# A change to a kernel

A Trainium2 kernel in raw Bass. Each change is traced through the code before it is run; then its result is given, and at the end why.

## The inputs

From the reference program:

~~~python
D_MODEL = 1024
BATCH = 1
SEQ = 512
DEPTH = 2
CHUNK = 64
N_META = 16
N_MIXERS = 2
D_FF = 4 * D_MODEL
EPS = 1e-6
M_HEADS = 8
M_DQK = D_MODEL // (2 * M_HEADS)
M_DV = D_MODEL // M_HEADS
M_QK = M_HEADS * M_DQK
M_V = M_HEADS * M_DV
M_IN = 2 * M_QK + 2 * M_V + 2 * M_HEADS
M_CHUNK = 64
A_HEADS = 8
A_DH = D_MODEL // (2 * A_HEADS)
A_DV = 2 * A_DH
Q_BLOCK = 128
SUBLN_EPS = 1e-5
N_MLSTM = (DEPTH + 1) // 2
N_DIFF = DEPTH // 2
kernel_name = "hybrid_mlstm_diffattn_stream_encoder"
_drawn_inputs = setup_inputs
def setup_inputs(seed: int = 0) -> dict:
    key = jax.random.key(seed)
    ks = jax.random.split(key, 16)
    nrm = jax.random.normal
    f32 = jnp.float32
    x = nrm(ks[0], (BATCH, SEQ, D_MODEL), f32)
    meta_tokens = nrm(ks[1], (N_META, D_MODEL), f32)
    norm_gains = 1.0 + 0.02 * nrm(ks[2], (DEPTH, 2, D_MODEL), f32)
    mlstm_w_in = nrm(ks[3], (N_MLSTM, D_MODEL, M_IN), f32) * D_MODEL ** -0.5
    ig_bias = 0.1 * nrm(ks[4], (N_MLSTM, M_HEADS), f32)
    fg_bias = jnp.linspace(3.0, 6.0, M_HEADS, dtype=f32)[None, :] + 0.1 * nrm(ks[5], (N_MLSTM, M_HEADS), f32)
    mlstm_b_gate = jnp.concatenate([ig_bias, fg_bias], axis=-1)
    mlstm_head_gain = 1.0 + 0.02 * nrm(ks[6], (N_MLSTM, M_V), f32)
    mlstm_w_out = nrm(ks[7], (N_MLSTM, M_V, D_MODEL), f32) * M_V ** -0.5
    diff_w_in = nrm(ks[8], (N_DIFF, D_MODEL, 3 * D_MODEL), f32) * D_MODEL ** -0.5
    diff_lambda = 0.1 * nrm(ks[9], (N_DIFF, 4, A_DH), f32)
    diff_head_gain = 1.0 + 0.02 * nrm(ks[10], (N_DIFF, A_HEADS * A_DV), f32)
    diff_w_out = nrm(ks[11], (N_DIFF, A_HEADS * A_DV, D_MODEL), f32) * (A_HEADS * A_DV) ** -0.5
    mlp_w_up = nrm(ks[12], (DEPTH, D_MODEL, D_FF), f32) * D_MODEL ** -0.5
    mlp_w_down = nrm(ks[13], (DEPTH, D_FF, D_MODEL), f32) * D_FF ** -0.5
    final_gain = 1.0 + 0.02 * nrm(ks[14], (D_MODEL,), f32)
    return {"x": x, "meta_tokens": meta_tokens, "norm_gains": norm_gains,
            "mlstm_w_in": mlstm_w_in, "mlstm_b_gate": mlstm_b_gate,
            "mlstm_head_gain": mlstm_head_gain, "mlstm_w_out": mlstm_w_out,
            "diff_w_in": diff_w_in, "diff_lambda": diff_lambda,
            "diff_head_gain": diff_head_gain, "diff_w_out": diff_w_out,
            "mlp_w_up": mlp_w_up, "mlp_w_down": mlp_w_down, "final_gain": final_gain}
def setup_inputs(seed=0):
    import zlib
    import numpy as np
    out = dict(_drawn_inputs(seed))
    spreads = {}
    factors = {'mlstm_head_gain': 5.08, 'diff_lambda': 8.0, 'diff_head_gain': 7.245, 'final_gain': 2.853}
    for name, (base, spread) in spreads.items():
        noise = np.random.default_rng([zlib.crc32(name.encode()), seed]).standard_normal(out[name].shape)
        drawn = base * np.exp(spread * noise) if base else spread * noise
        out[name] = __import__('jax').numpy.asarray(drawn.astype(out[name].dtype))
    for name, factor in factors.items():
        out[name] = (out[name] * factor).astype(out[name].dtype)
    return out
~~~

## The kernel

This version passes the check below. Parts that the changes do not touch are left out, as marked.

~~~python
from contextlib import ExitStack
import math
import concourse.bass as bass
from concourse import mybir
ALU = mybir.AluOpType
ACT = mybir.ActivationFunctionType
AX = mybir.AxisListType
F32 = mybir.dt.float32
F32R = mybir.dt.float32r
BF16 = mybir.dt.bfloat16
ds = bass.ds
P = 128
D = 1024
# ... lines 14 to 18 left out
FF = 4096
GROUPS = FF // D
# ... lines 21 to 37 left out
PLAIN = 2
DOWN_FROM = 5
PAIRS = 8 * GROUPS
def is_up(i):
    return 0 <= i < PAIRS and i % 8 < 4
def crossed(i):
    return is_up(i) and i >= PLAIN or crossed_down(i)
def crossed_down(i):
    return 0 <= i < PAIRS - 8 and i % 8 >= DOWN_FROM
def sent_down(i):
    return 0 <= i < PAIRS - 8 and i % 8 >= 4
def pe_order():
    for i in range(PAIRS):
        if not crossed(i):
# ... lines 52 to 62 stand in the diff
    return {x: n + 1 for n, x in enumerate(things)}
DONE = counted(pe_order())
READY = counted((i, e) for i in range(PAIRS) for e in (("A1", "S14", "S23", "A22") if crossed(i) else (0, 1)))
TAKEN = counted((i, m) for i in range(PAIRS) if not sent_down(i) for m in range(2))
SENT_OUT = counted((i, m) for i in range(PAIRS) if sent_down(i) for m in range(2))
RANK = counted(i for i in range(PAIRS) if crossed(i))
COPIED = counted((i, e) for i in range(PAIRS) if crossed(i) for e in ("P1", "P5", "U2"))
ADDED = counted((i, e) for i in range(PAIRS) if crossed(i) for e in ("C22", "C1"))
SENT = counted(i for i in range(PAIRS) if sent_down(i))
STEP = (counted(("gain_t", "meta_t0", "gate_mm", "u_t", "m_spread")) | counted(("hm_rd", "ym_hi", "ucol_rd"))
        | counted(("gain_rd", "ym_made", "gwh_done", "gw_ready", "ym_lo")))
FACTOR = 6
N_DONE, N_READY, N_TAKEN, N_OUT, N_CROSSED, N_COPIED, N_ADDED, N_SENT = (
    len(x) for x in (DONE, READY, TAKEN, SENT_OUT, RANK, COPIED, ADDED, SENT))
SLOT = {"A11": 0, "A12": 1, "S2": 2, "S3": 3, "S1": 4, "S4": 5, "A22": 6}
FORM = {"S1": 0, "S2": 1, "S3": 2, "A22": 3}
BLOCK_FORM = {"S2": 0, "S1": 1, "A22": 2, "S3": 3}
BLOCK_ORDER = ("S1", "S2", "S3", "A22")
BLOCK_MADE = {"S3": 1, "S1": 2, "S2": 3, "A22": 4}
BANK = {"A12": 0, "S1": 1, "S4": 1, "A11": 2, "S2": 2, "S3": 2, "A22": 2}
# ... lines 83 to 105 left out
TAIL = 4
# ... lines 107 to 109 left out
def in_tail(layer, i):
    return layer == 1 and i >= PAIRS - 2
def tail_count(first, part, j):
    return first + TAIL * part + j + 1
def tail_tokens(part):
    return slice(NMETA + XH * part, NMETA + XH * (part + 1))
# ... lines 116 to 118 left out
def wait(eng, sem, value):
    if not isinstance(value, int) or value > 0:
        eng.wait_ge(sem, value)
# ... lines 122 to 132 left out
def program(nc, a, out):
    with ExitStack() as ctx:
# ... lines 135 to 276 left out
        sqa_done, ah_done, a_ready = sems("sqa_done ah_done a_ready")
        m_raw = [sem(f"m_raw{i}") for i in range(RAW)]
        m_hi, m_lo, s_made, m_done, c_done, m_evac, m_out = sems("m_hi m_lo s_made m_done c_done m_evac m_out")
        yt_done, t_made, th_done, tl_done, p_copied = sems("yt_done t_made th_done tl_done p_copied")
        h_saved, h_back, b_made, b_hi, b_lo = sems("h_saved h_back b_made b_hi b_lo")
        h_sent = [sem(f"h_sent{m}") for m in range(2)]
        h_scaled, ms_rd, row_sum = sems("h_scaled ms_rd row_sum")
# ... lines 284 to 292 left out
        fore, aft = slice(0, 64), slice(64, 128)
# ... lines 294 to 324 left out
        def slots(i, m):
            return slice(20 * m, 20 * m + CB)
# ... lines 327 to 333 left out
        def pair_out(layer, i, m):
            b = bank_set(i) + 2 * m
            return ps[:, b:b + 2, 0:mlp_shape(layer)[1]] if crossed(i) else plain_out(layer, i, m)
        def pair_tokens(t, layer, i):
            return halves(t[:, mlp_shape(layer)[0]:T]) if crossed(i) or layer == 0 else t[:, NMETA:T]
# ... lines 339 to 344 left out
        def first_k(i):
            return slice(0, 4) if is_up(i) else slice(0, 8, 2)
        def second_k(i):
            return slice(4, 8) if is_up(i) else slice(1, 8, 2)
        def last_use(i, item):
            p = i - 2
            if crossed(p):
                return DONE[p, item]
            return DONE[p, 1 if item in ("S4", "A22") else 0]
        def last_plain_use(i, m):
            p = i - 2
            if crossed(p):
                return DONE[p, "A22" if m else "A12"]
            return DONE[p, m]
        def block_form(layer, name):
            t0, w = mlp_shape(layer)
            at = slice(t0 + w, T)
            return {"S1": yh[:, 0:4, at], "S2": yl[:, 0:4, at], "S3": ah[:, 0:8:2, at], "A22": al[:, 0:8:2, at]}[name]
        def form_count(layer, i, name):
            return 4 * ((GROUPS - 1) * layer + i // 8) + BLOCK_ORDER.index(name) + 1
# ... lines 365 to 367 left out
                return blocks_f[:, i % 8, 2 * m:2 * m + 2, 0:w]
            return halves(ab[m][:, t0:T])
        def sent_before(layer, i):
            return 16 * (N_SENT * layer + SENT[i] - 1)
# ... lines 372 to 377 stand in the diff
        def _(sp):
            def load_x(j):
                sp.dma_start(xin[:, :, 256 * j:256 * j + 256],
                             a["x"][0].rearrange("(i p) d -> p i d", p=P)[:, :, 256 * j:256 * j + 256]).then_inc(x_in[j], 16)
# ... lines 382 to 397 left out
            def head0(h, split):
                for j in range(3):
                    if split is not None:
                        sp.wait_ge(split_lo, split + j)
                    elif j > 0:
# ... lines 403 to 418 left out
            def mlp(layer):
                up = a["mlp_w_up"][layer]
                down = a["mlp_w_down"][layer].rearrange("(g k p) m -> g p k m", k=CB, p=P)
                for i in range(PAIRS):
# ... lines 423 to 425 left out
                    else:
                        sp.wait_ge(m_lo, layer * N_READY + READY[i - 2, "A22" if crossed(i - 2) else 1])
                    src = columns(up, g * D + 256 * j, 256) if is_up(i) else down[g, :, :, 256 * j:256 * j + 256]
# ... lines 429 to 451 left out
        def _(pool):
# ... lines 453 to 465 left out
            for c in range(1, CB - 1):
                pool.wait_ge(sq_done, c + 1)
                wait(pool, acc_done, c if c > 1 else 0)
# ... lines 469 to 481 left out
            def step0(hd, par, pair):
                n1, n2 = hd + 1, hd + 2
                if exists(n2):
                    wait(pool, dexp, n1)
# ... lines 486 to 494 left out
                if exists(n2):
# ... lines 496 to 500 left out
                    wait(pool, x_rd, n1)
# ... lines 502 to 506 left out
            def residuals(layer):
# ... lines 508 to 513 left out
                for i in range(PAIRS):
                    for m in range(2):
                        if not sent_down(i):
# ... lines 517 to 519 left out
                pool.wait_ge(m_done, N_DONE * layer + DONE[PAIRS - 9, "A22"])
                for m in range(2):
                    pool.wait_ge(h_sent[m], 16 * N_SENT * (layer + 1))
                for q in range(4):
                    if q > 0:
                        pool.wait_ge(m_done, N_DONE * layer + DONE[PAIRS - 9 + q, "A22"])
                    pool.dma_start(h[:, 2 * q:2 * q + 2, t0:T], h_sum[2 * q:2 * q + 2, :, t0:T].rearrange("k p t -> p k t")).then_inc(h_back, 16)
            residuals(0)
            pool.wait_ge(m_done, DONE[PAIRS - 5, "A22"])
# ... lines 529 to 558 left out
        def _(act):
            def copy(o, i, scale=1.0):
                return nc.scalar.activation(o, i, ACT.Copy, scale=scale)
            def split(u, k, layer):
# ... lines 563 to 565 left out
                wait(act, unit_done, u - RING + 1)
                copy(wh[:, k, :, :], raw[:, k // 2, :, P * (k % 2):P * (k % 2) + P]).then_inc(split_hi, 1)
            def split_unit(u, j, layer, head):
# ... lines 569 to 571 left out
                wait(act, unit_done, u - 2)
# ... lines 573 to 600 left out
            def square(c):
                wait(act, acc_done, c - 1)
# ... lines 603 to 626 left out
            def decays(n1, par, pair, between=None):
                wait(act, dsum_done, n1)
# ... lines 629 to 645 left out
            def step0(hd, par, pair):
                n1, nxt = hd + 1, exists(hd + 1)
                first = isinstance(hd, int) and hd < 0
                if exists(hd):
                    wait(act, pv_done, hd)
# ... lines 651 to 664 left out
                if exists(hd):
                    act.wait_ge(evac, hd * 3 + 3)
                    wait(act, w_done, hd)
# ... lines 668 to 675 left out
                if nxt:
                    act.wait_ge(evac, n1 * 3 + 1)
                    wait(act, s_done, hd)
# ... lines 679 to 688 left out
                if exists(hd):
                    act.wait_ge(pv_done, hd + 1)
                    wait(act, z_ready, hd)
                    wait(act, ssq_done, hd)
# ... lines 693 to 722 left out
                if nxt:
                    act.wait_ge(v_t, n1 + 1)
                    wait(act, pv_done, hd)
# ... lines 726 to 743 left out
            def out_product(layer, base, n, spans):
                for k in range(8):
                    if k < 4:
                        split(base + k + 4, k, layer)
                    elif k < 6:
# ... lines 749 to 758 left out
            def mlp(layer, spans):
# ... lines 760 to 763 left out
                def form_hi(i, group):
                    act.wait_ge(s_made, 4 * (ranks + RANK[i] - 1) + (3 if group == "S23" else 4))
                    act.wait_ge(m_done, items + last_use(i, "S3" if group == "S23" else "S4"))
                    rows = slice(8, 16) if group == "S23" else slice(16, 24)
                    copy(hi[1 - i % 2][:, rows, :], lof[1 - i % 2][:, rows, :]).then_inc(m_hi, 1)
                def natural_hi(i, both):
                    act.wait_ge(m_raw[i % 2], 16 * (PAIRS // 2 * layer + i // 2 + 1))
                    act.wait_ge(m_done, items + last_use(i, "A12" if both else "A22"))
# ... lines 772 to 775 left out
                def snap(i, what):
                    act.wait_ge(m_done, items + DONE[i, {"P1": "A11", "P5": "S1", "U2": "S2"}[what]])
                    if what == "P1":
                        if crossed(i - 1):
                            act.wait_ge(c_done, adds + ADDED[i - 1, "C1"])
                        elif i > PLAIN:
                            act.wait_ge(c_done, adds + ADDED[max(k for k in range(i) if crossed(k)), "C1"])
                        copy(pu[:, 0, 0:w], product_bank(layer, i, "A11")).then_inc(p_copied, 1)
                    elif what == "P5":
                        copy(p5[i % 2][:, 0:w], product_bank(layer, i, "S1")).then_inc(p_copied, 1)
                    else:
                        copy(pu[:, 1, 0:w], product_bank(layer, i, "S2")).then_inc(p_copied, 1)
                def positive(i, m):
                    if not crossed(i):
                        act.wait_ge(m_done, items + DONE[i, m])
                    else:
                        if m == 1:
                            act.wait_ge(m_done, items + DONE[i, "A22"])
                        act.wait_ge(c_done, adds + ADDED[i, "C22" if m else "C1"])
                    wait(act, ah_done, 8 * (4 * layer + i // 8) + 2 * (i % 8) + m - 1)
                    nc.scalar.activation(pair_tokens(tb[m], layer, i), pair_out(layer, i, m), ACT.Relu).then_inc(m_evac, 1)
                def squares(i, m):
                    k = 2 * (i % 8) + m
                    b = 8 * (4 * layer + i // 8) + k
                    if i > 0:
                        positive(i, m)
                    act.wait_ge(m_evac, layer * N_TAKEN + TAKEN[i, m])
                    wait(act, a_ready, b - 1)
                    if i == 0:
                        act.wait_ge(h_saved, 64 * (layer + 1))
                    elif i % 8 == 0:
                        act.wait_ge(m_done, items + DONE[i - 1, "A22"])
                    if i == PAIRS - 8:
                        act.wait_ge(h_sent[m], 16 * N_SENT * (layer + 1))
                    nc.scalar.activation(square_out(layer, i, m), halves(tb[m][:, t0:T]), ACT.Square).then_inc(sqa_done, 1)
                    nc.scalar.activation(ah[:, k, t0:T], tb[m][:, t0:T], ACT.Square).then_inc(ah_done, 1)
                def last_down(i, m):
# ... lines 813 to 816 left out
                    else:
                        wait(act, acc_done, 32 + k)
                        nc.scalar.activation(abuf[:, NMETA:T], h[:, k, NMETA:T], ACT.Square).then_inc(sq_done, 1)
                        copy(hg[:, k, :], h[:, k, NMETA:T], gains[:, 48 + k:49 + k]).then_inc(hg_done, 1)
                def send(i, m):
                    if not crossed(i):
                        act.wait_ge(m_done, items + DONE[i, m])
                    elif m == 0:
                        act.wait_ge(c_done, adds + ADDED[i, "C1"])
                    else:
                        act.wait_ge(m_done, items + DONE[i, "A22"])
                        act.wait_ge(c_done, adds + ADDED[i, "C22"])
# ... lines 829 to 835 stand in the diff
                def finish(i, m):
                    if sent_down(i):
                        send(i, m)
                    elif is_up(i):
                        squares(i, m)
                    elif i >= PAIRS - 4:
# ... lines 842 to 845 left out
                for i in range(PAIRS):
                    if i == 0:
                        plain_hi(layer, 1, 0)
                        plain_hi(layer, 1, 1)
                        norm_factor(norm, spans)
# ... lines 851 to 872 stand in the diff
                        form_hi(i + 1, "S14")
                    if crossed(i) and is_up(i) and not begins:
# ... lines 875 to 885 stand in the diff
                    elif 1 <= i < PAIRS - 1:
                        plain_hi(layer, i + 1, 1)
                    if sent_down(i) and i % 8 == DOWN_FROM - 1:
                        block_hi(i, "S1")
                        block_hi(i, "S2")
                    if not crossed(i) and not in_tail(layer, i):
                        if layer == 0 and i == PAIRS - 1:
                            act.wait_ge(m_done, DONE[i, 0])
# ... lines 894 to 900 stand in the diff
                            natural_hi(i + 2, True)
                        else:
                            plain_hi(layer, i + 2, 0)
                    elif layer == 0 and i == PAIRS - 1:
                        split_unit(U_IN1 + 1, 1, 1, 0)
                    if crossed(i):
                        finish(i, 0)
                        if crossed(i + 1):
# ... lines 909 to 919 left out
            def scores(n, i, c):
                act.wait_ge(max_done[c], n + 1)
                if c == 0:
                    wait(act, attn_rd, n - 1)
# ... lines 924 to 930 left out
            def turned(hd, n, i):
                act.wait_ge(at_t, n + 1)
                if i == 0:
                    wait(act, pv_done1, hd)
# ... lines 935 to 947 left out
            def step1(hd, par, pair):
# ... lines 949 to 976 left out
                if exists(hd - 1):
# ... lines 978 to 982 left out
                    wait(act, z_ready, hd + (HEADS - 1))
# ... lines 984 to 988 left out
                if exists(n1):
                    act.wait_ge(evac, n1 * 3 + (U_IN1 + 1))
                    wait(act, sc_done[1], hd * 4)
# ... lines 992 to 1007 left out
                elif exists(hd):
# ... lines 1009 to 1018 left out
                if exists(hd - 1):
                    act.wait_ge(ssq_done1, hd)
                    parts = (slice(0, X),) if exists(hd) else (slice(0, XH), slice(XH, X))
                    at = lambda c: slice(NMETA + c.start, NMETA + c.stop)
# ... lines 1023 to 1029 left out
                if exists(hd - 1) and not exists(hd):
                    for n in range(2):
                        cols = slice(XH * n, XH * (n + 1))
                        act.wait_ge(z_mul1, HEADS + n)
                        copy(ah[:, HEADS - 1, NMETA + XH * n:NMETA + XH * (n + 1)], zf[:, cols]).then_inc(zh_rd1, 1)
                elif exists(hd - 1) and not (isinstance(hd, int) and hd == HEADS - 1):
# ... lines 1036 to 1039 left out
            def tail_norm(j, part):
                k, cols = 4 + j, tail_tokens(part)
                act.wait_ge(m_evac, tail_count(2 * N_TAKEN - TAIL, part, j))
                act.wait_ge(acc_done, tail_count(36, part, j - 1) if j > 0 else 36)
                nc.scalar.activation(abuf[:, cols], h[:, k, cols], ACT.Square).then_inc(sq_done, 1)
                copy(hg[:, k, XH * part:XH * (part + 1)], h[:, k, cols], gains[:, 48 + k:49 + k]).then_inc(hg_done, 1)
            def tail_out(part):
# ... lines 1047 to 1052 left out
                for i in (2 * part, 2 * part + 1):
                    act.wait_ge(out_t[0], i + 1)
                    for q in range(2):
                        cols = slice(XH * q, XH * (q + 1))
# ... lines 1057 to 1064 left out
        def _(dve):
# ... lines 1066 to 1155 left out
            def column_sums(hd, fold):
                d = dsum
                at = lambda n: dmat[:, DCOL[n]:DCOL[n + 1]]
                wait(dve, den_done, hd)
# ... lines 1160 to 1169 left out
            def step0(hd, par, pair):
                n1, nxt = hd + 1, exists(hd + 1)
                first = isinstance(hd, int) and hd < 0
                if exists(hd):
# ... lines 1174 to 1183 left out
                    wait(dve, pv_done, hd)
# ... lines 1185 to 1210 left out
                elif nxt:
# ... lines 1212 to 1215 left out
                elif exists(hd):
                    dve.wait_ge(num_rd, hd + 1)
                    V.tensor_tensor(abuf[fore, :], abuf[fore, :], abuf[aft, :], ALU.add).then_inc(sq_fold, 1)
                if nxt and not first:
                    wait(dve, v_t, n1)
# ... lines 1221 to 1273 left out
            def out_product(layer, base, n, spans):
                for k in range(8):
# ... lines 1276 to 1278 left out
                    elif k < 6:
# ... lines 1280 to 1282 left out
            def y_forms(layer, norm, k):
                t0, w = mlp_shape(layer)
                kb, gain, made = k % 4, gains[:, 8 * norm + k:8 * norm + k + 1], 16 * layer
                first, second = h[:, k, t0:t0 + w], h[:, k, t0 + w:T]
                if k < 4:
                    dve.wait_ge(yt_done, 4 * layer + k + 1)
                    V.scalar_tensor_tensor(tf[:, 0, kb, 0:w], second, gain, thf[:, 2, kb, 0:w],
                                           ALU.mult, ALU.subtract).then_inc(t_made, 1)
                else:
                    dve.wait_ge(t_made, made + kb + 1)
                    for f, x, other in ((1, second, tf[:, 0, kb, 0:w]), (2, second, thf[:, 3, kb, 0:w]), (3, first, tf[:, 1, kb, 0:w])):
                        if f == 3:
                            dve.wait_ge(t_made, made + 4 + 3 * kb + 1)
                        V.scalar_tensor_tensor(tf[:, f, kb, 0:w], x, gain, other, ALU.mult, ALU.subtract).then_inc(t_made, 1)
            def mlp(layer, spans):
# ... lines 1298 to 1301 left out
                def form(i, name, after):
                    made = 4 * (ranks + RANK[i] - 1)
# ... lines 1304 to 1306 left out
                    out_rows = slice(4 * SLOT[name], 4 * SLOT[name] + 4)
                    x, y, op = {"S1": (a21, a22, ALU.add), "S3": (a11, a21, ALU.subtract),
                                "S2": (f[:, 16:20, :], a11, ALU.subtract), "S4": (a12, f[:, 8:12, :], ALU.subtract)}[name]
                    if name == "S1":
                        dve.wait_ge(m_raw[i % 2], 16 * (PAIRS // 2 * layer + i // 2 + 1))
                    wait(dve, s_made, after and made + after)
                    dve.wait_ge(m_done, items + last_use(i, name))
                    V.tensor_tensor(f[:, out_rows, :], x, y, op).then_inc(s_made, 1)
                def form_lo(i, group):
                    dve.wait_ge(s_made, 4 * (ranks + RANK[i]))
                    dve.wait_ge(m_hi, layer * N_READY + READY[i, group])
                    rows = slice(8, 16) if group == "S23" else slice(16, 24)
                    V.tensor_tensor(lo[1 - i % 2][:, rows, :], lof[1 - i % 2][:, rows, :],
                                    hi[1 - i % 2][:, rows, :].bitcast(F32), ALU.subtract).then_inc(m_lo, 1)
                def natural_lo(i, both):
                    dve.wait_ge(m_hi, layer * N_READY + READY[i, "A1" if both else "A22"])
                    rows, src = (slice(0, 8), raw[:, i % 2, :, 0:P]) if both else (slice(24, 28), raw[:, i % 2, second_k(i), P:2 * P])
                    V.tensor_tensor(lo[1 - i % 2][:, rows, :], src, hi[1 - i % 2][:, rows, :].bitcast(F32),
                                    ALU.subtract).then_inc(m_lo, 1)
                def block_of(i, m):
                    return 8 * (4 * layer + i // 8) + 2 * (i % 8) + m
                def total(i, name):
                    if name == "C1":
                        dve.wait_ge(m_done, items + DONE[i, "S4"])
# ... lines 1331 to 1333 left out
                    else:
                        dve.wait_ge(m_done, items + DONE[i, "S3"])
                        dve.wait_ge(p_copied, copies + COPIED[i, "P5"])
                        dve.wait_ge(*freed(layer, i - 2, 1))
                        o, x, y = c22_bank(layer, i), product_bank(layer, i, "S3"), p5[i % 2][:, 0:w]
                    V.tensor_tensor(o, x, y, ALU.add).then_inc(c_done, 1)
                def act_lo(i, m):
                    b, k = block_of(i, m), 2 * (i % 8) + m
                    dve.wait_ge(ah_done, b + 1)
# ... lines 1343 to 1355 stand in the diff
                                       "S2": (b11, b22, b11, ALU.add), "A22": (b21, b21, b11, ALU.subtract)}[name]
# ... lines 1357 to 1363 stand in the diff
                def scale_residual():
                    dve.wait_ge(ms_rd, layer + 1)
                    for q in range(4):
                        rows = h[:, 2 * q:2 * q + 2, t_in:T]
                        V.tensor_tensor(rows, rows, ab[1][:, t_in:T].unsqueeze(1).broadcast_to([P, 2, T - t_in]),
                                        ALU.mult).then_inc(h_scaled, 1)
                def refine_factor():
                    made, ms, r = FACTOR * layer + 5, ab[1][:, t_in:T], rb[:, t_in:T]
                    dve.wait_ge(rb_ready, norm + 1)
                    V.scalar_tensor_tensor(ms, ms, -1.0, r, ALU.mult, ALU.mult).then_inc(h_scaled, 1)
                    dve.wait_ge(h_scaled, made)
                    V.scalar_tensor_tensor(r, ms, 2.0, r, ALU.add, ALU.mult).then_inc(h_scaled, 1)
                    dve.wait_ge(h_scaled, made + 1)
                def evacuate(i, m):
# ... lines 1378 to 1380 left out
                    V.tensor_tensor(tokens(tbuf, spans), pair_out(layer, i, m), tokens(h[:, k, :], spans), ALU.add).then_inc(row_sum, 1)
                    dve.wait_ge(row_sum, 8 * layer + k + 1)
                    V.tensor_tensor(h[:, k, t_in:T], tbuf[:, t_in:T], rb[:, t_in:T], ALU.mult).then_inc(m_evac, 1)
                    if i >= PAIRS - 4:
                        dve.wait_ge(m_evac, layer * N_TAKEN + TAKEN[i, m])
# ... lines 1386 to 1398 left out
                    V.tensor_tensor(tl[:, n, :, 0:w], tf[:, n, :, 0:w], th[:, n, :, 0:w].bitcast(F32), ALU.subtract).then_inc(tl_done, 1)
                for i in range(PAIRS):
                    if i == 0:
                        plain_lo(layer, 1, 0)
# ... lines 1403 to 1409 stand in the diff
                        evacuate(i - 1, 1)
# ... lines 1411 to 1417 stand in the diff
                        total(i, "C22")
                        block_lo(i, "A22")
# ... lines 1420 to 1443 stand in the diff
                        plain_lo(layer, i + 1, 1)
                    if sent_down(i) and i % 8 == DOWN_FROM - 1:
                        block_lo(i + 1, "S3")
                    if layer == 0 and i == PAIRS - 1:
# ... lines 1448 to 1466 stand in the diff
                        split(U_IN1 + 1, 1)
                if layer == 0:
                    evacuate(PAIRS - 1, 1)
            out_product(0, U_OUT0, 1, ALL)
# ... lines 1471 to 1495 left out
            def weights(hd, n, i):
# ... lines 1497 to 1504 left out
                wait(dve, at_t, n - 3)
                if i == 0:
                    wait(dve, meta_t, hd)
# ... lines 1508 to 1534 left out
            def step1(hd, par, pair):
# ... lines 1536 to 1541 left out
                elif exists(hd - 1):
# ... lines 1543 to 1546 left out
                elif exists(hd):
# ... lines 1548 to 1581 left out
                elif exists(hd):
# ... lines 1583 to 1592 left out
                if exists(hd - 1):
                    for n, c in enumerate((slice(0, X),) if exists(hd) else (slice(0, XH), slice(XH, X))):
                        dve.wait_ge(rs_rd1, hd + n)
                        V.tensor_tensor(zf[:, c], zf[:, c], acc[:, NMETA + c.start:NMETA + c.stop], ALU.mult).then_inc(z_mul1, 1)
                if exists(n1):
                    wait(dve, v_t1, n1)
# ... lines 1599 to 1605 left out
                if exists(hd - 1) and not exists(hd):
                    for n in range(2):
                        cols = slice(NMETA + XH * n, NMETA + XH * (n + 1))
# ... lines 1609 to 1612 left out
                elif exists(hd - 1) and not (isinstance(hd, int) and hd == HEADS - 1):
# ... lines 1614 to 1617 left out
            def tail_sum(j, part):
                k, cols = 4 + j, tail_tokens(part)
                dve.wait_ge(m_done, tail_count(2 * N_DONE - TAIL, part, j))
                V.tensor_tensor(tbuf[:, cols], ps[:, j % 2, 0:XH], h[:, k, cols], ALU.add).then_inc(row_sum, 1)
                dve.wait_ge(row_sum, tail_count(12, part, j))
                V.tensor_tensor(h[:, k, cols], tbuf[:, cols], rb[:, cols], ALU.mult).then_inc(m_evac, 1)
                if (part, j) == (1, TAIL - 1):
                    return
                dve.wait_ge(sq_done, tail_count(36, part, j))
                dve.wait_ge(acc_done, tail_count(36, part, j - 1) if j > 0 else 36)
# ... lines 1628 to 1643 left out
        def _(pe):
            mm = nc.tensor.matmul
            def blocks(u, slot, mh, ml, spans, bank, free, kb0=0, kb1=CB, block_wait=None):
                if kb0 == 0:
                    pe.wait_ge(split_lo, u + 1)
                    wait(pe, evac, free)
                for kb in range(kb0, kb1):
                    if block_wait is not None:
                        block_wait(kb)
# ... lines 1653 to 1668 left out
            def y_block(n):
                return lambda kb: pe.wait_ge(y_ready, 8 * n + kb + 1)
            def z_block(layer):
                return lambda kb: pe.wait_ge(z_ready, HEADS * layer + kb + 1)
# ... lines 1673 to 1697 left out
            def step0(hd, par, pair):
                n1, nxt = hd + 1, exists(hd + 1)
                first = isinstance(hd, int) and hd < 0
                if exists(hd):
                    pe.wait_ge(stack_lo, hd + 1)
                    wait(pe, p_ready, hd)
# ... lines 1704 to 1765 left out
                if nxt:
                    pe.wait_ge(evac, n1 * 3 + 2)
                    wait(pe, t_rd, n1)
# ... lines 1769 to 1772 left out
            def turn_x(c):
                pe.wait_ge(x_in[c // 2], 16)
                wait(pe, y_ready, c - 3)
# ... lines 1776 to 1800 left out
            for kb in range(CB):
                pe.wait_ge(y_ready, kb + 1)
# ... lines 1803 to 1824 left out
            def turn_out(c, tiles):
                for i in tiles:
                    pe.wait_ge(hg_done, c + 1 if c < 4 else tail_count(4, i // 2, c - 4))
# ... lines 1828 to 1831 left out
            def mlp(layer, spans):
# ... lines 1833 to 1837 left out
                def plain(i, m, first, end):
# ... lines 1839 to 1842 left out
                    for kb in range(first, end):
                        if (i, m) == (0, 0):
                            pe.wait_ge(y_ready, 8 * norm + kb + 1)
                        if not is_up(i) and i % 8 == 4 and m == 0:
                            pe.wait_ge(a_ready, 8 * (4 * layer + i // 8) + kb + 1)
# ... lines 1848 to 1861 left out
                def product(i, name):
# ... lines 1863 to 1870 left out
                    if name in ("A11", "S1", "A12"):
                        pe.wait_ge(*freed(layer, i - 2, int(name == "A11")))
                    elif name == "A22":
                        pe.wait_ge(c_done, adds + ADDED[i, "C22"])
                    else:
                        pe.wait_ge(p_copied, copies + COPIED[i, {"S2": "P1", "S4": "P5", "S3": "U2"}[name]])
# ... lines 1877 to 1915 left out
            def part(n1, j, kb0, kb1, block_wait=None):
# ... lines 1917 to 1919 left out
                if first:
# ... lines 1921 to 1923 left out
                    if j == 0 and kb0 == 0:
                        pe.wait_ge(m_evac, N_TAKEN - 1)
                blocks(n1 * 3 + (U_IN1 + j), j, yh, yl, SEQ if j == 0 else ALL, bank, free, kb0, kb1, block_wait)
            def scores(n, i, par):
                w = NMETA + P * (i + 1)
                cuts = [(0, w)] if i < 3 else ALL
                for c in range(2):
                    wait(pe, exp_done[c], n)
                    tile = slice(P * i, P * (i + 1))
# ... lines 1933 to 1937 left out
            def turn(n, i):
                pe.wait_ge(attn_rd, n + 1)
                wait(pe, atl_rd, n)
# ... lines 1941 to 1962 left out
            def squares(n, folded):
                pe.wait_ge(pv_rd1, n + 1)
                pe.wait_ge(sq_lo1, n + 1)
                last = mm(ps[:, B_PV1, :], head_mean[:, :], sqh1[:, :], start=True, stop=folded)
                if not folded:
                    last = mm(ps[:, B_PV1, :], head_mean[:, :], sql1[:, :], start=False, stop=True)
                last.then_inc(ssq_done1, 1)
# ... lines 1970 to 1973 left out
            def step1(hd, par, pair):
# ... lines 1975 to 1997 left out
                elif last_head:
                    out_part(0, 0, 3)
                if exists(hd):
                    pe.wait_ge(evac, hd * 3 + (U_IN1 + 3))
                    wait(pe, exp_done[1], hd * 4)
                    wait(pe, hln_done1, hd - 1)
# ... lines 2004 to 2009 left out
                    elif last_head:
# ... lines 2011 to 2013 left out
                if exists(hd):
# ... lines 2015 to 2019 left out
                    elif last_head:
# ... lines 2021 to 2026 left out
                if exists(hd):
                    wait(pe, metal_rd, hd)
                    wait(pe, meta_dup, hd)
                    wait(pe, vtl_rd1, hd + 1)
# ... lines 2031 to 2033 left out
                elif last_head:
# ... lines 2035 to 2039 left out
                elif last_head:
# ... lines 2041 to 2045 left out
                elif nxt:
# ... lines 2047 to 2051 left out
                if exists(hd - 1) and not last_head:
                    squares(hd - 1, exists(hd))
# ... lines 2054 to 2062 left out
                if last_head:
                    squares(hd - 1, True)
# ... lines 2065 to 2070 left out
                out_part(k, 7, CB)
            for k in range(4, 8):
                unit(U_OUT1 + k, k, ah, al, SEQ)
            mlp(1, SEQ)
            def tail(j, part):
# ... lines 2076 to 2082 stand in the diff
                        last = mm(ps[:, j % 2, 0:XH], x[half][:, 20 * m + kb, :], y[:, kb, c0:c0 + XH],
                                  start=(kb == 0 and n == 0), stop=(kb == CB - 1 and n == 2))
                last.then_inc(m_done, 1)
            def squares_sum(part, squares, first, end):
                for i in range(2):
                    t0 = NMETA + XH * part + P * i
                    last = mm(ps[:, (2, 6)[part] + i, 0:1], squares[:, t0:t0 + P], ones[:, 0:1], start=first, stop=end)
                if end:
                    last.then_inc(fsum, 1)
            for j in range(TAIL):
# ... lines 2093 to 2096 left out
            pe.wait_ge(acc_done, tail_count(36, 0, TAIL - 1))
# ... lines 2098 to 2103 left out
            pe.wait_ge(acc_done, tail_count(36, 1, TAIL - 2))
# ... lines 2105 to 2110 left out
            pe.wait_ge(sq_done, tail_count(36, 1, TAIL - 1))
# ... lines 2112 to 2118 left out
def kernel(**inputs):
    import numpy as _np
    import concourse.bacc as _bacc
    from concourse import mybir as _mybir
    from concourse.bass_utils import run_bass_kernel_spmd as _run
# ... lines 2124 to 2134 left out
~~~

## The check

Each version is built for the chip and then run in the instruction-level simulator with its race detector on. The run must end, and the outputs must be finite and agree with the reference within bounds. A version can fail by a data race, a semaphore race, a deadlock, NaN or inf, wrong values, a read of memory that it has not written, or a refusal by the build. The simulator fills memory that was never written with NaN and refuses most reads of bytes that still belong to an earlier tile.

## Change 1, to the kernel above

~~~diff
--- before.py
+++ after.py
@@ -52,11 +52,19 @@
             yield from [(i, 0), (i, 1)]
             continue
         if not crossed(i - 1):
-            yield from [(i, "A11"), (i, "A12"), (i, "S1"), (i, "S2")]
+            yield from [(i, "A11"), (i, "A12")]
+            if not is_up(i):
+                yield from [(i + 1, "A11"), (i + 1, "A12")]
+            yield from [(i, "S1"), (i, "S2")]
+        elif is_up(i) or crossed(i - 2):
+            yield from [(i, "S2"), (i, "A12")]
         else:
-            yield from [(i, "S2"), (i, "A12")]
+            yield from [(i, "S2")]
         if crossed(i + 1):
-            yield from [(i, "S4"), (i, "S3"), (i + 1, "A11"), (i + 1, "S1"), (i, "A22")]
+            yield from [(i, "S4"), (i, "S3")]
+            if is_up(i) or crossed(i - 1):
+                yield from [(i + 1, "A11")]
+            yield from [(i + 1, "S1"), (i, "A22")]
         else:
             yield from [(i, "S3"), (i, "S4"), (i, "A22")]
 def counted(things):
@@ -372,6 +380,8 @@
         def freed(layer, i, m):
             if sent_down(i):
                 return m_out, N_OUT * layer + SENT_OUT[i, m]
+            if i >= PAIRS - 4:
+                return row_sum, 8 * layer + 2 * (i - PAIRS + 4) + m + 1
             return m_evac, N_TAKEN * layer + TAKEN[i, m]
         block = ctx.enter_context(nc.Block())
         @block.sync
@@ -829,7 +839,7 @@
                     wait(act, h_sent[m], sent_before(layer, i))
                     copy(pair_tokens(ab[m], layer, i), pair_out(layer, i, m)).then_inc(m_out, 1)
                 def block_hi(i, name):
-                    act.wait_ge(b_made, 8 * ((GROUPS - 1) * layer + i // 8) + 4 + BLOCK_MADE[name])
+                    act.wait_ge(b_made, 12 * ((GROUPS - 1) * layer + i // 8) + 8 + BLOCK_MADE[name])
                     if name in ("S3", "A22"):
                         act.wait_ge(m_done, items + DONE[i - i % 8 + DOWN_FROM - 1, 1])
                     copy(block_form(layer, name), blocks_f[:, :, BLOCK_FORM[name], 0:w]).then_inc(b_hi, 1)
@@ -851,22 +861,29 @@
                         for n in range(4):
                             forms_hi(n)
                     begins = crossed(i) and not crossed(i - 1)
+                    if i == 1:
+                        positive(0, 1)
                     if sent_down(i - 1):
                         send(i - 1, 1)
                     if sent_down(i) and i % 8 == 4:
                         squares(i - 1, 1)
                     if begins:
                         snap(i, "P1")
-                        if is_up(i):
-                            squares(i - 1, 1)
-                        else:
+                        if i == PLAIN:
+                            squares(0, 0)
+                            squares(0, 1)
+                        if not is_up(i):
                             block_hi(i, "S3")
                         snap(i, "P5")
+                        if i == PLAIN:
+                            squares(1, 0)
                     first_down = begins and not is_up(i)
                     if crossed(i + 1) and first_down and DOWN_FROM > 5:
                         form_hi(i + 1, "S14")
                     if crossed(i) and (begins or not is_up(i)):
                         snap(i, "U2")
+                    if i == PLAIN:
+                        squares(1, 1)
                     if first_down:
                         block_hi(i, "A22")
                     if crossed(i + 1) and not (first_down and DOWN_FROM > 5):
@@ -875,11 +892,7 @@
                         snap(i, "U2")
                     if crossed(i + 1):
                         form_hi(i + 1, "S23")
-                    if i == 1:
-                        positive(0, 1)
-                        squares(0, 0)
-                        squares(0, 1)
-                    elif i > 0 and not in_tail(layer, i - 1) and not sent_down(i - 1) and not (sent_down(i) and i % 8 == 4) and not begins:
+                    if i > 1 and not in_tail(layer, i - 1) and not sent_down(i - 1) and not (sent_down(i) and i % 8 == 4) and not begins:
                         finish(i - 1, 1)
                     if crossed(i + 1):
                         natural_hi(i + 1, False)
@@ -894,7 +907,7 @@
                             split_unit(U_IN1, 0, 1, 0)
                         if i == 0:
                             positive(0, 0)
-                        else:
+                        elif i > 1:
                             finish(i, 0)
                     if i + 2 < PAIRS:
                         if crossed(i + 2):
@@ -1343,13 +1356,13 @@
                     V.tensor_tensor(halves(al[:, k, t0:T]), square_out(layer, i, m), halves(ah[:, k, t0:T]).bitcast(F32),
                                     ALU.subtract).then_inc(a_ready, 1)
                 def block_forms(i, names, part):
-                    made = 8 * ((GROUPS - 1) * layer + i // 8) + 4 * part
-                    kb = slice(2 * part, 2 * part + 2)
+                    made = 12 * ((GROUPS - 1) * layer + i // 8) + 4 * part
+                    kb = (slice(0, 2), slice(2, 3), slice(3, 4))[part]
                     b11, b12, b21, b22 = (blocks_f[:, kb, n, 0:w] for n in range(4))
                     for name in names:
                         if name == "S3":
-                            dve.wait_ge(sqa_done, block_of(2 * part + i - i % 8 + 1, 1) + 1)
-                            dve.wait_ge(a_ready, block_of(2 * part + i - i % 8 + 1, 1) + 1)
+                            dve.wait_ge(sqa_done, block_of(part + i - i % 8 + 1, 1) + 1)
+                            dve.wait_ge(a_ready, block_of(part + i - i % 8 + 1, 1) + 1)
                         else:
                             dve.wait_ge(b_made, made + BLOCK_MADE[name] - 1)
                         o, x, y, op = {"S3": (b22, b22, b12, ALU.subtract), "S1": (b12, b12, b11, ALU.subtract),
@@ -1357,7 +1370,7 @@
                         V.tensor_tensor(o, x, y, op).then_inc(b_made, 1)
                 def block_lo(i, name):
                     n = BLOCK_FORM[name]
-                    dve.wait_ge(b_made, 8 * ((GROUPS - 1) * layer + i // 8) + 4 + (3 if name in ("S1", "S3") else 4))
+                    dve.wait_ge(b_made, 12 * ((GROUPS - 1) * layer + i // 8) + 8 + (3 if name in ("S1", "S3") else 4))
                     dve.wait_ge(b_hi, form_count(layer, i, name))
                     V.tensor_tensor(blocks_r[:, :, n, 0:w], blocks_f[:, :, n, 0:w], block_form(layer, name).bitcast(F32),
                                     ALU.subtract).then_inc(b_lo, 1)
@@ -1403,7 +1416,6 @@
                         plain_lo(layer, 1, 1)
                         for n in range(4):
                             forms_lo(n)
-                        scale_residual()
                     begins = crossed(i) and not crossed(i - 1)
                     up_before = crossed(i - 1) and is_up(i - 1)
                     if i > 0 and not is_up(i - 1) and not in_tail(layer, i - 1) and not sent_down(i - 1):
@@ -1411,7 +1423,7 @@
                     if sent_down(i) and i % 8 == 4:
                         act_lo(i - 1, 0)
                         act_lo(i - 1, 1)
-                        block_forms(i, ("S3", "S1", "S2"), 1)
+                        block_forms(i, ("S3", "S1", "S2"), 2)
                     if crossed(i + 1):
                         form_lo(i + 1, "S14")
                     if begins and not is_up(i):
@@ -1420,24 +1432,30 @@
                     if up_before and not sent_down(i):
                         act_lo(i - 1, 0)
                     if sent_down(i) and i % 8 == 4 and DOWN_FROM > 5:
-                        block_forms(i, ("A22",), 1)
+                        block_forms(i, ("A22",), 2)
                     if sent_down(i) and i % 8 == DOWN_FROM - 1:
+                        natural_lo(i + 2, True)
                         block_lo(i, "S1")
                         if DOWN_FROM == 5:
-                            block_forms(i, ("A22",), 1)
+                            block_forms(i, ("A22",), 2)
                         block_lo(i, "S2")
                     if crossed(i + 1):
                         form_lo(i + 1, "S23")
+                    if i < PAIRS - 8 and i % 8 == 3:
+                        block_forms(i, ("S3", "S1", "S2", "A22"), 0)
                     if crossed(i) and not (begins and not is_up(i)):
                         total(i, "C22")
                     if crossed(i) and crossed(i + 1):
                         total(i, "C1")
-                    if i > 1 and is_up(i - 1) and not sent_down(i):
+                    if i == PLAIN:
+                        for n in range(4):
+                            act_lo(n // 2, n % 2)
+                    elif i > 1 and is_up(i - 1) and not sent_down(i):
                         act_lo(i - 1, 1)
                     if crossed(i) and not crossed(i + 1):
                         total(i, "C1")
                     if i < PAIRS - 8 and i % 8 == 3:
-                        block_forms(i, ("S3", "S1", "S2", "A22"), 0)
+                        block_forms(i, ("S3", "S1", "S2", "A22"), 1)
                     if crossed(i + 1):
                         natural_lo(i + 1, False)
                     elif 1 <= i < PAIRS - 1:
@@ -1448,19 +1466,17 @@
                         split(U_IN1, 0)
                     if i == PLAIN:
                         refine_factor()
-                    if i == 1:
-                        act_lo(0, 0)
-                        act_lo(0, 1)
-                    if is_up(i) and not crossed(i) and i > 0:
-                        act_lo(i, 0)
                     elif not is_up(i) and not in_tail(layer, i) and not sent_down(i):
                         evacuate(i, 0)
                     if crossed(i + 2):
-                        natural_lo(i + 2, True)
+                        if not (sent_down(i) and i % 8 == DOWN_FROM - 1):
+                            natural_lo(i + 2, True)
                         form(i + 2, "S1", 0)
                         form(i + 2, "S3", 0)
                         form(i + 2, "S2", 1)
                         form(i + 2, "S4", 3)
+                        if i == 0:
+                            scale_residual()
                     elif i + 2 < PAIRS:
                         plain_lo(layer, i + 2, 0)
                     elif layer == 0 and i == PAIRS - 1:
@@ -2076,7 +2092,7 @@
                 i, m = tail_unit(j)
                 if part == 0:
                     pe.wait_ge(m_lo, N_READY + READY[i, m])
-                pe.wait_ge(m_evac, tail_count(2 * N_TAKEN - TAIL, part, j - 2))
+                pe.wait_ge(row_sum, tail_count(12, part, j - 2))
                 c0, half = NMETA + XH * part, 1 - i % 2
                 for kb in range(CB):
                     for n, (x, y) in enumerate(((hi, ah), (hi, al), (lo, ah))):
~~~

### Trace

1. The hunks, in order.
- `pe_order`: in a down run (pairs 5, 13, 21) A11 and A12 of the next pair move ahead of S1. The `DONE` numbers change.
- `freed`: pairs from 28 on return `row_sum` in place of `m_evac`.
- `block_hi`: `b_made` goes from 8 to 12 counts a group.
- ACT loop head: `positive(0, 1)` moves to the start of trip 1. At `PLAIN` (pair 2), `squares(0,0)`, `squares(0,1)`, `squares(1,0)` and `squares(1,1)` stand among the snaps. Buffers `tb`, `ah`, `blocks_f`; semaphores `m_evac`, `sqa_done`, `ah_done`, `a_ready`.
- ACT later: the trip-1 squares go, and `finish(i, 0)` runs only for `i > 1`.
- `block_forms`, `block_lo`: three parts (kb 0:2, 2:3, 3:4), base 12.
- DVE loop: `scale_residual` moves; `natural_lo(i + 2, True)` moves up at pairs 4, 12, 20; part 0 is issued earlier; the four early `act_lo` calls gather at trip 2, after the totals; `act_lo` in trip 1 is removed.
- `tail`: PE waits on `row_sum` instead of `m_evac`.

2. `pe_order` by hand. `crossed` holds for 2, 3, 5 to 11, 13 to 19 and 21 to 27.
- Pair 2 gives A11, A12, S1, S2, S4, S3, (3,A11), (3,S1), (2,A22), as before.
- Pair 5 gives A11, A12, (6,A11), (6,A12), S1, S2, S4, S3, (6,S1), (5,A22).
- Pair 6 gives S2, S4, S3, (7,A11), (7,S1), A22.
- Pair 7 gives S2, A12 and so on.

Each product appears once, so `DONE` is a proper numbering. Is the early (6,A11) free to write its bank? `freed(layer, 4, 1)` is `m_out`, raised by `send(4, 1)`, which ACT issues at the head of trip 5 before `snap(5, "P1")`. That closes it.

3. `b_made`: part p starts at 12·group + 4p, and each part makes four counts. `block_hi` waits base + 8 + `BLOCK_MADE`, the last part. Part 0 needs squares of pair 1 (`part + 1`), part 1 pair 2, part 2 pair 3. Rows kb 0:2, 2:3 and 3:4 match pairs 0 and 1, then 2, then 3. Consistent.

4. Now the ACT stream in layer 0, trips 0 to 2. Trip 0 issues `positive(0, 0)`. Trip 1 issues `positive(0, 1)`; its former squares are gone, and `elif i > 1` keeps `finish(1, 0)` out. Trip 2 (`begins`, `i == PLAIN`, up) runs `snap(2, "P1")`, `squares(0,0)`, `squares(0,1)`, `snap(2, "P5")`, `squares(1,0)`, `snap(2, "U2")`, `squares(1,1)`, then `form_hi(3, "S14")`.

5. The waits in each square: `wait(act, a_ready, b - 1)` with `b = 8 * (4 * layer + i // 8) + k` and `k = 2 * (i % 8) + m`.
- (0,0): b = 0, value -1, no wait.
- (0,1): b = 1, value 0, no wait.
- (1,0): b = 2, value 1, a real wait.
- (1,1): b = 3, value 2.

In `positive(1, 0)`, `ah_done` must reach 1, which `squares(0,0)` on ACT itself gives. So `squares(1,0)` needs one `a_ready` increment before ACT goes on.

6. Who gives `a_ready` its first count? The printed increment is in `act_lo`: `.then_inc(a_ready, 1)`. The PE wait at pair 4, `8 * (4 * layer + i // 8) + kb + 1`, confirms that the count starts from zero in layer 0, one per block. On DVE:
- Trip 0: none.
- Trip 1: the removed lines held `act_lo(0, 0)`, `act_lo(0, 1)` and `act_lo(i, 0)`. What stays needs `i > 1`, `up_before`, or pair 4.
- Trip 2: `up_before` is `crossed(1) and ...`, false. The first call is `if i == PLAIN: for n in range(4): act_lo(n // 2, n % 2)`.

Those four stand after `form_lo(3, "S14")`, `form_lo(3, "S23")`, `total(2, "C22")` and `total(2, "C1")`.

7. Can DVE reach that loop while ACT sits in `squares(1,0)`? `form_lo(3, "S14")` runs first, since `crossed(3)` holds, and does `dve.wait_ge(m_hi, layer * N_READY + READY[3, "S14"])`. That count comes from `form_hi(3, "S14")`, the copy with `.then_inc(m_hi, 1)`. In trip 2 the first guard, `first_down and DOWN_FROM > 5`, is false, so `form_hi` stands at the second guard, after `squares(1,0)`, `snap(2, "U2")` and `squares(1,1)`.

Could later `m_hi` counts arrive some other way? The printed increments are ACT instructions in this same program order. So DVE waits for ACT, and ACT waits in `squares(1,0)` for DVE. The Trainium skill states that the ScalarE and VectorE queues are strict FIFO, so neither engine can run the later instruction past the blocked one.

8. A second arm confirms it. Even past `form_lo`, `total(2, "C22")` waits `DONE[2, "S3"]`. PE holds S3 on `p_copied` at `COPIED[2, "U2"]` = 3, and `snap(2, "U2")` stands behind `squares(1,0)` on ACT. The loop ACT, PE, DVE, ACT closes too.

In the old order trip 1 of DVE gave `act_lo(0, 0)` and `act_lo(0, 1)`, so `a_ready` reached 2 with no need of trip 2. The new order removed that supply and left the wait in `squares` unedited.

9. Is the blocked point reached at all? `snap(2, "P5")` needs `DONE[2, "S1"]`. A12 and S1 wait on `freed(layer, 0, 0)`, and A11 on `freed(layer, 0, 1)`, all `m_evac` counts raised by `positive(0, 0)` and `positive(0, 1)`, already issued. So PE gets through A11, A12 and S1, and ACT arrives at `squares(1,0)`.

10. Remaining places, briefly. At pair 4, DVE now emits `m_lo` as (5,S14), (6,A1), (5,S23), (5,A22), while `READY` still numbers (5,A22) before (6,A1). The load of pair 7 waits `READY[5, "A22"]`, now met by `form_lo(5, "S23")`, before `natural_lo(5, False)` has read `raw[:, 1]`. From the printed lines, that is a DMA write unordered with a DVE read. It lies at pair 5, past the stop in trip 2.

11. The tail: `row_sum` marks the end of the read of `ps[:, j % 2]`, in `tail_sum`'s first instruction, so that bank is free at that count. With j - 2 the value is 12 + 4·part + j - 1, which covers the tile that last used the same bank. Closes.

12. Weighing. The race at pair 7's load is real on the printed waits but comes later in the program. The stop in layer 0, trip 2, needs no particular timing: ACT needs `a_ready` 1, DVE cannot produce it before `m_hi` from ACT. The forecast is a hang.

Verdict before the run: it deadlocks (chance of passing: 2 in 100).

### Result

The version deadlocked.

~~~text
DeadlockException: Deadlock detected!
simulate(): machine quiescent with 33 timeline(s) still parked — deadlock:
  core 0 I-1304: parked on SemWait { wait: SyncWait { sync_type: semaphore, id: 137, ant_name: Some("a_ready"), wait_mode: sem_ge_imm, wait_value: Some(1), wait_reg: None }, receive_overhead_ns: 8 }
  core 0 I-249: parked on SemWait { wait: SyncWait { sync_type: semaphore, id: 141, ant_name: Some("m_lo"), wait_mode: sem_ge_imm, wait_value: Some(12), wait_reg: None }, receive_overhead_ns: 0 }
  core 0 I-4119: parked on SemWait { wait: SyncWait { sync_type: semaphore, id: 140, ant_name: Some("m_hi"), wait_mode: sem_ge_imm, wait_value: Some(10), wait_reg: None }, receive_overhead_ns: 7 }
  core 0 I-569: parked on SemWait { wait: SyncWait { sync_type: semaphore, id: 146, ant_name: Some("m_out"), wait_mode: sem_ge_imm, wait_value: Some(1), wait_reg: None }, receive_overhead_ns: 8 }
  core 0 I-8310: parked on SemWait { wait: SyncWait { sync_type: semaphore, id: 151, ant_name: Some("p_copied"), wait_mode: sem_ge_imm, wait_value: Some(3), wait_reg: None }, receive_overhead_ns: 29 }
[cut]
~~~

## Trying a fix

Steps 5 to 7: the park on `a_ready` 1 is `squares(1, 0)`; that on `m_hi` 10 is `form_lo(3, "S14")`. Needed: pair 0's `act_lo` calls before it; pair 1's can stay. Step 10's load needs one more `m_lo` count. The message is cut.

~~~diff
--- before.py
+++ after.py
@@ -435,5 +435,6 @@
                         sp.wait_ge(split_lo, (U_OUT0, U_OUT1)[layer] + (6, 8)[i])
                     else:
-                        sp.wait_ge(m_lo, layer * N_READY + READY[i - 2, "A22" if crossed(i - 2) else 1])
+                        sp.wait_ge(m_lo, layer * N_READY + READY[i - 2, "A22" if crossed(i - 2) else 1]
+                                   + (crossed_down(i - 2) and i % 8 == DOWN_FROM + 2))
                     src = columns(up, g * D + 256 * j, 256) if is_up(i) else down[g, :, :, 256 * j:256 * j + 256]
                     sp.dma_start(raw[:, i % 2, :, :], src).then_inc(m_raw[i % 2], 16)
@@ -1425,4 +1426,7 @@
                         act_lo(i - 1, 1)
                         block_forms(i, ("S3", "S1", "S2"), 2)
+                    if i == PLAIN:
+                        act_lo(0, 0)
+                        act_lo(0, 1)
                     if crossed(i + 1):
                         form_lo(i + 1, "S14")
@@ -1449,6 +1453,6 @@
                         total(i, "C1")
                     if i == PLAIN:
-                        for n in range(4):
-                            act_lo(n // 2, n % 2)
+                        act_lo(1, 0)
+                        act_lo(1, 1)
                     elif i > 1 and is_up(i - 1) and not sent_down(i):
                         act_lo(i - 1, 1)
~~~

`a_ready` reaches 2 before DVE asks for `m_hi` 10, which covers `squares(1, 0)` and `squares(1, 1)`; block order is unchanged. The loads of pairs 7, 15 and 23 then wait for all four `m_lo` counts, so `natural_lo` of pairs 5, 13 and 21 has read its raw slot. The main risk is an ordering in the left-out product waits or evacuations that the deadlock hid; a pass is more likely than not. Chance of passing: 77 in 100.

The patched version passed the check.

The pass confirms that `act_lo(0, 0)` and `act_lo(0, 1)` ahead of `form_lo(3, "S14")` break the cycle; the patched version was not run on a chip. This cures the fault with every wait kept. It gives up part of the change: only pair 1's `act_lo` calls still stand after the totals. The longer `m_lo` wait for pairs 7, 15 and 23 was not tested alone, so the pass does not prove that hunk necessary.

## Why change 1 failed

The deciding rule: two in-order engines must not each wait for an instruction behind the other's wait. It comes from the code's order and the strict FIFO queues that the Trainium skill's page on PSUM states for ScalarE and VectorE. In the passing kernel `act_lo(0, 0)` and `act_lo(0, 1)` in trip 1 stood ahead of `form_lo(3, "S14")`. A chip would hang too; not run.

The trace in hindsight. The forecast was right. Steps 5 to 7 decided it. The PE half of step 8's second arm is confirmed by the parked `p_copied` wait; DVE stopped at `form_lo`, before `total(2, "C22")`.

Step 2's bank closure and step 11 for j below 2 in part 0 lean on bank maps left out. The failing run leaves those and step 10 open.

Step 10's second fault recounts correctly: after (5,A1), the increments S14, (6,A1), S23 reach `READY[5, "A22"]` one early. No run showed it, as the stop came first. The patched version keeps the early `natural_lo(i + 2, True)` and has the load wait for one count more, which `natural_lo(5, False)` gives.

To carry over. When a producer's calls move to a later place on one in-order engine, recount every surviving wait on their semaphore, and check that nothing ahead of the new place needs, directly or through a third engine, an instruction that stands behind such a wait.
